# Attention softmax normalisation deferred to the merge stage, with V hi and lo stacked in one matmul and background work re-paced

A Trainium2 kernel in Tile, reviewed for correctness before it was run.

## The reference

~~~python
import jax, jax.numpy as jnp
from jax import lax
import numpy as np
D_MODEL = 1024
BATCH = 1
SEQ = 1024
DEPTH = 1
DEC_BATCH = 1
DEC_SEQ = 64
PAST_LEN = 128
CHUNK = 64
N_HEADS = 8
N_KV_HEADS = 2
HEAD_DIM = 64
GROUP = N_HEADS // N_KV_HEADS
IDX_HEADS = 8
IDX_DIM = 64
TOPK_MAX = 256
Q_BLOCK = 128
CONV_CH = 512
CONV_WIDTH = 31
D_FF = 2816
ROPE_THETA = 10000.0
EPS = 1e-6
Q_COLS = N_HEADS * HEAD_DIM
KV_COLS = N_KV_HEADS * HEAD_DIM
IDXQ_COLS = IDX_HEADS * IDX_DIM
GATE_COLS = 2 * D_MODEL
SPLIT_SIZES = (Q_COLS, KV_COLS, KV_COLS, IDXQ_COLS, IDX_DIM, IDX_HEADS, 2 * CONV_CH, GATE_COLS)
IN_COLS = sum(SPLIT_SIZES)
kernel_name = "dsa_conformer_gated_streaming_step"
def _rms(x, g):
    x32 = x.astype(jnp.float32)
    y = x32 * lax.rsqrt(jnp.mean(x32 * x32, axis=-1, keepdims=True) + EPS)
    return (y * g.astype(jnp.float32)).astype(x.dtype)
def _layernorm(x, g, b):
    x32 = x.astype(jnp.float32)
    mu = jnp.mean(x32, axis=-1, keepdims=True)
    var = jnp.mean(jnp.square(x32 - mu), axis=-1, keepdims=True)
    y = (x32 - mu) * lax.rsqrt(var + EPS)
    return (y * g.astype(jnp.float32) + b.astype(jnp.float32)).astype(x.dtype)
def _rope(x, pos):
    d = x.shape[-1]
    inv = ROPE_THETA ** (-jnp.arange(0, d, 2, dtype=jnp.float32) / d)
    ang = pos.astype(jnp.float32)[:, None] * inv[None, :]
    cos = jnp.cos(ang)[None, :, None, :]
    sin = jnp.sin(ang)[None, :, None, :]
    x32 = x.astype(jnp.float32)
    x1, x2 = x32[..., : d // 2], x32[..., d // 2:]
    out = jnp.concatenate([x1 * cos - x2 * sin, x2 * cos + x1 * sin], axis=-1)
    return out.astype(x.dtype)
def _swiglu(x, g, w_in, w_out):
    a, b = jnp.split(_rms(x, g) @ w_in, 2, axis=-1)
    return (jax.nn.silu(a) * b) @ w_out
def _dsa_attention(q, k, v, q_idx, k_idx, w_idx, q_pos):
    B, T = q.shape[0], q.shape[1]
    L = k.shape[1]
    top = min(TOPK_MAX, L // 4)
    qb = min(Q_BLOCK, T)
    nb = T // qb
    key_pos = jnp.arange(L, dtype=jnp.int32)
    def blocks(a):
        return jnp.moveaxis(a.reshape((B, nb, qb) + a.shape[2:]), 1, 0)
    def one_block(args):
        qq, qi, wi, pos = args
        limit = (pos // CHUNK + 1) * CHUNK
        admissible = key_pos[None, :] < limit[:, None]
        s = jnp.einsum('bqhd,bsd->bqhs', qi, k_idx).astype(jnp.float32)
        score = jnp.einsum('bqh,bqhs->bqs', wi.astype(jnp.float32), jax.nn.relu(s))
        score = jnp.where(admissible[None], score, -jnp.inf)
        _, sel = lax.top_k(score, top)
        valid = sel < limit[None, :, None]
        kg = jax.vmap(lambda kb, ib: kb[ib])(k, sel)
        vg = jax.vmap(lambda vb, ib: vb[ib])(v, sel)
        qg = qq.reshape(B, qb, N_KV_HEADS, GROUP, HEAD_DIM)
        logits = jnp.einsum('bqcgd,bqncd->bqcgn', qg, kg).astype(jnp.float32) * (HEAD_DIM ** -0.5)
        logits = jnp.where(valid[:, :, None, None, :], logits, -jnp.inf)
        p = jax.nn.softmax(logits, axis=-1).astype(vg.dtype)
        o = jnp.einsum('bqcgn,bqncd->bqcgd', p, vg)
        return o.reshape(B, qb, N_HEADS * HEAD_DIM)
    out = lax.map(one_block, (blocks(q), blocks(q_idx), blocks(w_idx), q_pos.reshape(nb, qb)))
    return jnp.moveaxis(out, 0, 1).reshape(B, T, N_HEADS * HEAD_DIM)
def _layer(x, past_k, past_v, past_idx_k, past_conv,
           ffn1_norm, ffn1_w_in, ffn1_w_out, mix_norm, w_in, b_gate,
           conv_w, conv_b, conv_ln_g, conv_ln_b, conv_w_out, attn_w_out, w_out,
           ffn2_norm, ffn2_w_in, ffn2_w_out):
    B, T, _ = x.shape
    P = past_k.shape[1]
    pos = P + jnp.arange(T, dtype=jnp.int32)
    h = x + 0.5 * _swiglu(x, ffn1_norm, ffn1_w_in, ffn1_w_out)
    u = _rms(h, mix_norm)
    z = u @ w_in
    points = np.cumsum(SPLIT_SIZES)[:-1].tolist()
    q, k, v, qi, ki, wi, conv_in, gate = jnp.split(z, points, axis=-1)
    q = _rope(q.reshape(B, T, N_HEADS, HEAD_DIM), pos)
    k = _rope(k.reshape(B, T, N_KV_HEADS, HEAD_DIM), pos)
    v = v.reshape(B, T, N_KV_HEADS, HEAD_DIM)
    qi = _rope(qi.reshape(B, T, IDX_HEADS, IDX_DIM), pos)
    ki = _rope(ki.reshape(B, T, 1, IDX_DIM), pos)[:, :, 0]
    wi = wi * (IDX_HEADS ** -0.5)
    k_all = jnp.concatenate([past_k, k], axis=1)
    v_all = jnp.concatenate([past_v, v], axis=1)
    ki_all = jnp.concatenate([past_idx_k, ki], axis=1)
    attn = _dsa_attention(q, k_all, v_all, qi, ki_all, wi, pos)
    ca, cb = jnp.split(conv_in, 2, axis=-1)
    c = ca * jax.nn.sigmoid(cb)
    c_pad = jnp.concatenate([past_conv, c], axis=1)
    dc = lax.conv_general_dilated(c_pad, conv_w[:, None, :], window_strides=(1,), padding='VALID',
                                  dimension_numbers=('NWC', 'WIO', 'NWC'),
                                  feature_group_count=CONV_CH) + conv_b
    conv_out = jax.nn.silu(_layernorm(dc, conv_ln_g, conv_ln_b)) @ conv_w_out
    g_a, g_c = jnp.split(jax.nn.sigmoid(gate + b_gate), 2, axis=-1)
    merged = g_a * (attn @ attn_w_out) + g_c * conv_out
    h = h + merged @ w_out
    h = h + 0.5 * _swiglu(h, ffn2_norm, ffn2_w_in, ffn2_w_out)
    return h, k, v, ki, c_pad[:, -(CONV_WIDTH - 1):]
def setup_inputs(seed: int = 0) -> dict:
    key = jax.random.key(seed)
    ks = jax.random.split(key, 32)
    f32 = jnp.float32
    def nrm(i, shape, scale):
        return jax.random.normal(ks[i], shape, f32) * scale
    def gain(i, shape):
        return 1.0 + 0.02 * jax.random.normal(ks[i], shape, f32)
    return {
        "x_prompt": nrm(0, (BATCH, SEQ, D_MODEL), 1.0),
        "x_sample": nrm(1, (DEC_BATCH, DEC_SEQ, D_MODEL), 1.0),
        "cache_k": nrm(2, (DEPTH, DEC_BATCH, PAST_LEN, N_KV_HEADS, HEAD_DIM), 1.0),
        "cache_v": nrm(3, (DEPTH, DEC_BATCH, PAST_LEN, N_KV_HEADS, HEAD_DIM), 1.0),
        "cache_idx_k": nrm(4, (DEPTH, DEC_BATCH, PAST_LEN, IDX_DIM), 1.0),
        "state_conv": nrm(5, (DEPTH, DEC_BATCH, CONV_WIDTH - 1, CONV_CH), 0.5),
        "ffn1_norm": gain(6, (DEPTH, D_MODEL)),
        "ffn1_w_in": nrm(7, (DEPTH, D_MODEL, 2 * D_FF), D_MODEL ** -0.5),
        "ffn1_w_out": nrm(8, (DEPTH, D_FF, D_MODEL), D_FF ** -0.5),
        "mix_norm": gain(9, (DEPTH, D_MODEL)),
        "w_in": nrm(10, (DEPTH, D_MODEL, IN_COLS), D_MODEL ** -0.5),
        "b_gate": nrm(11, (DEPTH, GATE_COLS), 0.01),
        "conv_w": nrm(12, (DEPTH, CONV_WIDTH, CONV_CH), CONV_WIDTH ** -0.5),
        "conv_b": nrm(13, (DEPTH, CONV_CH), 0.01),
        "conv_ln_g": gain(14, (DEPTH, CONV_CH)),
        "conv_ln_b": nrm(15, (DEPTH, CONV_CH), 0.01),
        "conv_w_out": nrm(16, (DEPTH, CONV_CH, D_MODEL), CONV_CH ** -0.5),
        "attn_w_out": nrm(17, (DEPTH, Q_COLS, D_MODEL), Q_COLS ** -0.5),
        "w_out": nrm(18, (DEPTH, D_MODEL, D_MODEL), D_MODEL ** -0.5),
        "ffn2_norm": gain(19, (DEPTH, D_MODEL)),
        "ffn2_w_in": nrm(20, (DEPTH, D_MODEL, 2 * D_FF), D_MODEL ** -0.5),
        "ffn2_w_out": nrm(21, (DEPTH, D_FF, D_MODEL), D_FF ** -0.5),
        "final_norm": gain(22, (D_MODEL,)),
    }
def reference(x_prompt, x_sample, cache_k, cache_v, cache_idx_k, state_conv,
              ffn1_norm, ffn1_w_in, ffn1_w_out, mix_norm, w_in, b_gate,
              conv_w, conv_b, conv_ln_g, conv_ln_b, conv_w_out, attn_w_out, w_out,
              ffn2_norm, ffn2_w_in, ffn2_w_out, final_norm):
    hp, hs = x_prompt, x_sample
    Bp = x_prompt.shape[0]
    dt = x_prompt.dtype
    kp_l, vp_l, ip_l, cp_l = [], [], [], []
    ks_l, vs_l, is_l, cs_l = [], [], [], []
    for l in range(DEPTH):
        w = (ffn1_norm[l], ffn1_w_in[l], ffn1_w_out[l], mix_norm[l], w_in[l], b_gate[l],
             conv_w[l], conv_b[l], conv_ln_g[l], conv_ln_b[l], conv_w_out[l], attn_w_out[l], w_out[l],
             ffn2_norm[l], ffn2_w_in[l], ffn2_w_out[l])
        hp, kp, vp, ip, cp = _layer(
            hp,
            jnp.zeros((Bp, 0, N_KV_HEADS, HEAD_DIM), dt),
            jnp.zeros((Bp, 0, N_KV_HEADS, HEAD_DIM), dt),
            jnp.zeros((Bp, 0, IDX_DIM), dt),
            jnp.zeros((Bp, CONV_WIDTH - 1, CONV_CH), dt),
            *w)
        hs, ks_, vs_, is_, cs_ = _layer(hs, cache_k[l], cache_v[l], cache_idx_k[l], state_conv[l], *w)
        kp_l.append(kp); vp_l.append(vp); ip_l.append(ip); cp_l.append(cp)
        ks_l.append(ks_); vs_l.append(vs_); is_l.append(is_); cs_l.append(cs_)
    y_prompt = _rms(hp, final_norm)
    y_sample = _rms(hs, final_norm)
    return (y_prompt, y_sample,
            jnp.stack(kp_l), jnp.stack(vp_l), jnp.stack(ip_l), jnp.stack(cp_l),
            jnp.stack(ks_l), jnp.stack(vs_l), jnp.stack(is_l), jnp.stack(cs_l))
_drawn_inputs = setup_inputs
def setup_inputs(seed=0):
    import zlib
    import numpy as np
    out = dict(_drawn_inputs(seed))
    spreads = {}
    factors = {'ffn1_norm': 3.551,
     'b_gate': 8.0,
     'conv_b': 8.0,
     'conv_ln_g': 29.845,
     'conv_ln_b': 56.545,
     'ffn2_norm': 7.493,
     'final_norm': 7.973,
     'cache_k': 2.774}
    for name, (base, spread) in spreads.items():
        noise = np.random.default_rng([zlib.crc32(name.encode()), seed]).standard_normal(out[name].shape)
        drawn = base * np.exp(spread * noise) if base else spread * noise
        out[name] = __import__('jax').numpy.asarray(drawn.astype(out[name].dtype))
    for name, factor in factors.items():
        out[name] = (out[name] * factor).astype(out[name].dtype)
    return out
~~~

## The kernel before

This version passed the check below.

Parts that the change does not touch are left out, as marked.

~~~python
from contextlib import ExitStack
from itertools import chain
from statistics import NormalDist
import numpy as np
import concourse.bass as bass
import concourse.tile as tile
from concourse import mybir
F32 = mybir.dt.float32
F32R = mybir.dt.float32r
BF16 = mybir.dt.bfloat16
I32 = mybir.dt.int32
I16 = mybir.dt.int16
U16 = mybir.dt.uint16
AF = mybir.ActivationFunctionType
ALU = mybir.AluOpType
AX = mybir.AxisListType
P = 128
D = 1024
KT = 8
FF = 2816
SEQ = 1024
SMP = 64
PAST = 128
T = SEQ + SMP
CHUNKS = [(0, 364), (364, 362), (726, 362)]
WMAX = 364
HW = 272
GROUPS = [4, 4, 4, 3, 3, 4]
LEAD = 3
NRAW = 3
AHEAD, LAG = 2, 2
SC = 'PV'
RB = 2
MB = 2
PSLOTS = (0, 1, 2, 3, 4)
EPS = 1e-6
WAHEAD = 4000
NPART = 6
NOPEN = 3
RAHEAD = 200
PAHEAD = 60
TORD = (8, 5, 6, 7, 4, 3, 2, 1, 0)
NLG, NPT = 3, 2
GPRE = 8
ROUNDS = 6
STOP = float(2 ** 126)
LOW = -1e36
MS = lambda nc: set()
FILL = {7: 1, 6: 1, 8: 2, 5: 1, 4: 1, 3: 2, 2: 2, 1: 2, 0: 2}
THI = 6000
NEG = -(2.0 ** 100)
TOP_P = 256
TOP_S = (PAST + SMP) // 4
CW = 31
KCOLS = SEQ + PAST + SMP
PAR = {}
# ... lines 57 to 61 left out
NPAR = _o
STILES = [(128 * i, 128, 0, 128 * (i + 1), TOP_P) for i in range(2, 8)]
STILES.append((SEQ, SMP, SEQ, PAST + SMP, TOP_S))
YOFF = []
_o = 0
# ... lines 67 to 69 left out
YCOLS = _o
NT = len(STILES)
SORD = (5, 4, 3, 2, 1, 0, 6)
ATILES = [(128 * i, 128, 0, 128 * (i + 1)) for i in range(8)] + [(SEQ, SMP, SEQ, PAST + SMP)]
BOFF = []
# ... lines 75 to 78 left out
BCOLS = _o
# ... lines 80 to 82 left out
def search_table():
    nd = NormalDist()
    t = np.zeros((P, 14, NT), np.float32)
    for n, (t0, rows, k0, L, top_) in enumerate(STILES):
        for half in range(2):
            r = slice(64 * half, 64 * half + 64)
            A = L - 64 * (1 - half) * (rows == P)
            z = nd.inv_cdf(1 - (top_ - 4) / A)
            t[r, 0, n], t[r, 1, n] = z, 1 / (A * nd.pdf(z))
        t[:, 2:6, n] = top_ - 3.9, top_, 1 / L, NEG * (L - top_)
    t[:, 6:] = np.tile(np.arange(8) - 3.4, NT).reshape(8, NT)
    return t.reshape(P, -1)
class Kern:
    def __init__(self, tc, a):
# ... lines 97 to 100 left out
        self.turn = 0
        self.weng = tc.nc.gpsimd
    def pool(self, es, name, bufs=1, side="left", space=None):
        kw = {"name": name, "bufs": bufs}
        if space is not None:
            kw["space"] = space
        else:
            kw["side"] = side
        return es.enter_context(self.tc.tile_pool(**kw))
    def wload(self, off, n):
        nc = self.nc
        raw = self.wraw.tile([P, 1024], F32, name="raw", tag="raw")
        hi = self.wsp.tile([P, 1024], F32R, name="whi", tag="whi")
        lo = self.wsp.tile([P, 1024], F32R, name="wlo", tag="wlo")
        with self.tc.high_priority(WAHEAD):
            nc.sync.dma_start(raw[:, :n], self.a["wf"][off:off + P * n].rearrange("(p n) -> p n", p=P))
            nc.scalar.activation(hi[:, :n], raw[:, :n], AF.Copy)
            self.weng.tensor_tensor(lo[:, :n], raw[:, :n], hi[:, :n], op=ALU.subtract)
        return hi, lo
    def w(self, n=1024):
# ... lines 121 to 123 left out
    def woff(self, n=1024):
        o = self.off
        self.off += P * n
        return o
    def mm3(self, out, wh, wl, xh, xl, first, last):
        t = self.nc.tensor
        t.matmul(out, wh, xh, start=first, stop=False)
        t.matmul(out, wh, xl, start=False, stop=False)
        t.matmul(out, wl, xh, start=False, stop=last)
    def proj(self, out, wt, xh, xl, nk, o0=0):
        wh, wl = wt
        for k in range(nk):
            o = o0 + k * P
            self.mm3(out, wh[:, o:o + P], wl[:, o:o + P], xh(k), xl(k), k == 0, k == nk - 1)
    def psum(self):
        return self.ps.tile([P, 512], F32, name="ps", tag="ps")
    def split(self, hi, lo, x, eng=None):
        nc = self.nc
        nc.scalar.activation(hi, x, AF.Copy)
        (eng or nc.vector).tensor_tensor(lo, x, hi, op=ALU.subtract)
    def blocks(self, w):
        return [min(b, w - P) for b in range(0, w, P)]
    def colsum(self, tiles, w):
        ps = self.psum()
# ... lines 148 to 160 left out
    def rsqrt(self, src, scale, tmp):
        nc = self.nc
        n = src.shape[1]
        v, t, r = (tmp.tile([P, 4], F32, name=f"r{x}", tag=f"r{x}", bufs=4)[:, :n] for x in "vty")
# ... lines 165 to 173 left out
    def stats(self, h, t0, w, tmp, res):
        nc = self.nc
        acc = tmp.tile([P, HW], F32, name="acc", tag="acc", bufs=2)[:, :w]
# ... lines 177 to 190 left out
    def apply(self, h, t0, w, par, y, out, tmp, bank=lambda k: False):
        with self.tc.high_priority(PAHEAD):
            r = self.spread(y, w)
        for k in range(KT):
            with self.tc.high_priority(PAHEAD):
                x = self.psum()[:, :w] if bank(k) else tmp.tile([P, HW], F32, name="t", tag="t")[:, :w]
# ... lines 197 to 200 left out
    def new_act(self):
        xh = self.act.tile([P, KT, WMAX], F32R, name="xh", tag="xh")
        xl = self.act.tile([P, KT, WMAX], F32R, name="xl", tag="xl")
        return xh, xl
    def xtiles(self):
        return [self.act.tile([P, T], F32R, name="x", tag="x") for _ in range(14)]
    def xop(self, o):
        return (x.rearrange("p (k w) -> p k w", k=4) for x in self.X[2 * o:2 * o + 2])
    def prep(self, h, s, par, ys, tmp):
# ... lines 210 to 212 left out
        self.X = self.xtiles()
        def put(o, i, x, eng):
            xh, xl = self.xop(o)
            self.split(xh[:, i, :], xl[:, i, :], x, eng)
        V, G = nc.vector, nc.gpsimd
# ... lines 218 to 232 left out
        for i in range(4):
            with self.tc.high_priority(PAHEAD):
                x12, t3, t2 = (self.psum()[:, :HW] for _ in range(3))
                x22 = tmp.tile([P, HW], F32, name="t", tag="t")
# ... lines 237 to 249 left out
    def wops(self, offs, a11=True):
        nc = self.nc
        res = [None] * 7
        with self.tc.high_priority(WAHEAD):
            ra, rb = (self.wraw.tile([P, 1024], F32, name="raw", tag="raw") for _ in range(2))
# ... lines 255 to 259 left out
            s = [self.wsum.tile([P, 512], F32, name="s", tag="s") if i % 2 else self.psum() for i in range(4)]
            def put(o, x):
                t = self.wpart.tile([P, 1024], F32R, name="wp", tag="wp")
# ... lines 263 to 274 left out
    def halves(self, raw):
        hi = self.wsp.tile([P, 1024], F32R, name="whi", tag="whi")
        lo = self.wsp.tile([P, 1024], F32R, name="wlo", tag="wlo")
# ... lines 278 to 292 left out
    def up(self, w, gp, tp, lead=None):
# ... lines 294 to 297 left out
        u3 = tp.tile([P, HW], F32, name="u3", tag="u3", bufs=2)
# ... lines 299 to 307 left out
        g = gp.tile([P, 2 * HW], F32R, name="gh", tag="gh"), gp.tile([P, 2 * HW], F32R, name="gl", tag="gl")
        c = self.product(w[5], 5)
        v(c, u3, c, op=ALU.add)
        v(c, sa, c, op=ALU.mult)
        self.split(g[0][:, :HW], g[1][:, :HW], c)
        c = self.product(w[6], 6)
        v(c, u2, c, op=ALU.add)
        nc.scalar.activation(c, c, AF.Silu)
        v(c, c22, c, op=ALU.mult)
        self.split(g[0][:, HW:], g[1][:, HW:], c)
        return g
    def ffn_offs(self):
        return [([(self.woff(), self.woff()) for _ in range(G)], [self.woff(2 * G * P) for _ in range(4)])
                for G in GROUPS]
    def ffn(self, h, s, offs, gp, tp, steps, tail, lead=0, ready=(), last=False):
        nc = self.nc
        for gi, (wi, wo) in enumerate(offs):
            G = len(wi)
# ... lines 326 to 328 left out
            for j in range(n):
                with self.tc.high_priority(WAHEAD):
                    ra = self.wraw.tile([P, 1024], F32, name="raw", tag="raw")
                    nc.sync.dma_start(ra, self.a["wf"][wi[j][0]:wi[j][0] + P * 1024].rearrange("(p n) -> p n", p=P))
                    w = self.halves(ra)
                t = gp.tile([P, 2 * HW], F32, name="gf", tag="gh")
# ... lines 335 to 344 left out
            def part(dm, c, p, js):
                wh, wl = wu[dm // per]
                b = slice(c * HW, c * HW + HW)
                for j in js:
                    o = ((dm % per) * G + j) * P
                    self.mm3(p, wh[:, o:o + P], wl[:, o:o + P], gs[j][0][:, b], gs[j][1][:, b], j == 0, j == G - 1)
            def ph2(tiles, n, then):
                ps = {}
                for i, (dm, c) in enumerate(tiles):
# ... lines 354 to 370 left out
                    then(dm, c)
            if gi < len(offs) - 1 or not last:
                ph2([(dm, c) for dm in range(KT) for c in (0, 1)], NOPEN,
                    (lambda dm, c: c and next(steps, None)) if gi < len(offs) - 1 else tail)
            else:
                for c in (0, 1):
                    wu.clear()
                    ph2([(dm, c) for dm in range(KT)], 0 if c else NOPEN, tail)
    def run(self):
        tc, nc, a = self.tc, self.nc, self.a
        PS = bass.MemoryType.PSUM
        with ExitStack() as top:
            dram = top.enter_context(tc.tile_pool(name="scratch", bufs=1, space=bass.MemoryType.DRAM))
            d_h = dram.tile([P, KT * T], F32, name="d_h")
            d_q = dram.tile([2, 256, T], F32, name="d_q")
            d_qi = dram.tile([2, 256, T], F32, name="d_qi")
            d_k = dram.tile([2, P, KCOLS], F32, name="d_k")
            d_v = dram.tile([P, 10, P], F32, name="d_v")
            d_c = dram.tile([4, P, 1148], F32, name="d_c")
            d_dc = dram.tile([4, P, 1118], F32, name="d_dc")
            d_g = dram.tile([16, P, T], F32, name="d_g")
            d_mp = dram.tile([8, P, T], F32, name="d_mp")
            d_at = dram.tile([512, T], F32, name="d_at")
            cst = self.pool(top, "cst")
            edge = self.pool(top, "edge", side="right").tile([P, 24], F32, name="edge")
            nc.gpsimd.memset(edge, 0.0)
            self.ones = cst.tile([P, P], F32, name="ones")
            nc.gpsimd.memset(self.ones, 1.0)
            self.par = cst.tile([P, 192], F32, name="par")[:, :NPAR]
            nc.sync.dma_start(self.par, a["par"])
            ident = self.ident = cst.tile([P, P], F32, name="ident")
            nc.sync.dma_start(ident, a["ident"])
            hb = cst.tile([P, 32], F32, name="hb")
            for n_, o_, w_ in (("bgate", 0, 16), ("lnb", 16, 4)):
                q0 = PAR[n_][0]
                nc.vector.tensor_scalar(hb[:, o_:o_ + w_], self.par[:, q0:q0 + w_], 0.5, None, op0=ALU.mult)
            wq = cst.tile([P, 12, 8], F32, name="wq")
# ... lines 408 to 416 left out
            self.spare = self.act.tile([P, 8, HW], F32, name="spare", tag="spare", bufs=1)
            U = []
            def u_apply(h, t0, y, tp):
                if not U:
                    U.extend(self.xtiles())
                    t = self.act.tile([P, 2, T], F32R, name="u", tag="spare", bufs=1)
                    U.extend((t[:, 0, :], t[:, 1, :]))
                t = slice(t0, t0 + HW)
                yield from self.apply(h, t0, HW, "mix", y,
                                      lambda k, x: self.split(U[k][:, t], U[KT + k][:, t], x,
                                                              nc.vector if k % 2 else nc.gpsimd),
                                      tp, lambda k: k % 2)
            ps_es = ExitStack()
            self.ps = self.pool(ps_es, "ps8", 8, space=PS)
            ff = ExitStack()
            h = self.pool(ff, "h1", 1, side="right").tile([P, KT, T], F32, name="h")
# ... lines 433 to 453 left out
            def tail_a(dm, c):
                if c == 0 and dm in PSLOTS:
                    next(pb, None)
            self.ffn(h, 0, offs, gp, tp, chain(pa, ss[2], ss[3]), tail_a, LEAD, pa)
# ... lines 458 to 460 left out
            def tail_b(dm, c):
                if c == 0:
                    if dm == 0:
                        ua.append(chain(*(u_apply(h, i * HW, yu[i], tp) for i in (0, 1))))
                    next(ua[0], None)
                if c == 1 and dm == 2:
                    run(su[2])
                    ua.append(u_apply(h, 2 * HW, yu[2], tp))
                if c == 1 and dm > 3:
                    next(ua[1])
                next(su[2 + c])
            self.ffn(h, 1, offs, gp, tp, chain(su[0], su[1]), tail_b, last=True)
            nc.sync.dma_start(d_h[:, :, 2 * HW:], h[:, :, 2 * HW:])
            def last_u():
# ... lines 475 to 479 left out
            def uproj(wt, c):
                w = CHUNKS[c][1]
                t = slice(CHUNKS[c][0], CHUNKS[c][0] + w)
                p = self.psum()[:, :w]
                self.proj(p, wt, lambda k: U[k][:, t], lambda k: U[KT + k][:, t], KT)
                return p
            def tables(es):
                tb = self.pool(es, "tab", 1)
                cos = tb.tile([P, T], F32, name="cos")
                sin = tb.tile([P, T], F32, name="sin")
# ... lines 490 to 492 left out
            def rope(tb, pa, pb, c, dst, keep=None):
# ... lines 494 to 496 left out
                m = [rp.tile([P, WMAX], F32, name=f"m{i}", tag=f"m{i}", bufs=MB)[:, :w] for i in range(2)]
                o = rp.tile([P, 2, WMAX], F32, name="ro", tag="ro", bufs=RB)
# ... lines 499 to 523 left out
            def conv_in(t, ep, steps=iter(())):
                wb, wa = self.w(), self.w()
                for cs in ((0, 1), (2,)):
                    sgs = {}
                    for c in cs:
                        w = CHUNKS[c][1]
                        sgs[c] = ep.tile([P, WMAX], F32, name="sg", tag="sg", bufs=3)[:, :w]
# ... lines 531 to 548 left out
            with ExitStack() as es:
                ep = self.pool(es, "evict0", 1)
                zpad = ep.tile([P, 30], F32, name="zpad", tag="zpad")
# ... lines 552 to 563 left out
            bias = bp.tile([P, BCOLS], BF16, name="bias")
# ... lines 565 to 569 left out
            Y = kp.tile([P, YCOLS], F32, name="Y")
            def conv(t, dve):
                x = "d" if dve else "p"
                if dve:
                    for s0, w in ((0, 374), (374, 372), (746, 372)):
                        ci = cvp_.tile([P, 589], F32, name="ci", tag="ci" + x)[:, :w + 30]
                        nc.sync.dma_start(ci, d_c[t, :, s0:s0 + w + 30])
                        ac = lgi.tile([P, 512], F32, name="acc", tag="lgi")[:, :w]
# ... lines 578 to 582 left out
                        co = cvp_.tile([P, 559], F32, name="ac", tag="ac" + x)[:, :w]
# ... lines 584 to 586 left out
                for s0 in (0, 559):
                    ci = cvp_.tile([P, 589], F32, name="ci", tag="ci" + x)
                    nc.sync.dma_start(ci, d_c[t, :, s0:s0 + 589])
                    ac = cvp_.tile([P, 559], F32, name="ac", tag="ac" + x)
                    nc.scalar.activation(ac, ci[:, 0:559], AF.Identity, scale=par("convw", t * CW),
                                         bias=par("convb", t))
                    for j in range(1, CW):
                        pd = cvp_.tile([P, 559], F32, name="pd", tag="pd", bufs=2)
# ... lines 595 to 597 left out
            def load_q(pool, src, t0, rows, qpool=None, qb=2, n=1280):
                raw = pool.tile([P, n], F32, name="raw2", tag="raw2", bufs=2 if n == 1280 else 1)[:, 0:1024]
# ... lines 600 to 603 left out
                qt = (qpool or pool).tile([P, 8, P], F32R, name="qt", tag="qt", bufs=qb)[:, :, :rows]
# ... lines 605 to 607 left out
            def load_k(pool, r0, name, tmp=None):
                kh = pool.tile([P, KCOLS], F32R, name=f"kh{name}")
                kl = pool.tile([P, KCOLS], F32R, name=f"kl{name}")
                raw = (tmp or pool).tile([P, 1280], F32, name="raw2", tag="raw2", bufs=1 if tmp else 2)[:, 0:KCOLS]
# ... lines 612 to 621 left out
            with ExitStack() as es:
                r1 = self.pool(es, "rope1", 1, side="right")
                wz = r1.tile([8, T], F32, name="wz")
                ck = r1.tile([P, 2, PAST], F32, name="ck")
                nc.sync.dma_start(ck, a["ckT"].rearrange("a p c -> p a c"))
                nc.sync.dma_start(d_k[:, :, SEQ:SEQ + PAST].rearrange("a p c -> p a c"), ck)
                cv = r1.tile([P, P], F32, name="cv")
# ... lines 629 to 647 left out
            vT = r2.tile([P, T], F32, name="vT")
# ... lines 649 to 654 left out
            F = kp.tile([P, YCOLS], F32, name="F")
            small = lambda n, w=NT: kp.tile([P, w], F32, name=n)
# ... lines 657 to 659 left out
            best = kp.tile([P, NT, 8], F32, name="best")
            flags = kp.tile([P, 32], F32, name="flags")
            turned = kp.tile([P, 32], F32, name="turned")
            flag = kp.tile([P, 1], I32, name="flag")
            fill = kp.tile([P, 1], F32, name="fill")
# ... lines 665 to 669 left out
            zt = kp.tile([P, 14 * NT], F32, name="zt")
# ... lines 671 to 680 left out
            for n in SORD:
# ... lines 682 to 685 left out
                for hd in range(8):
                    nb = 2 if L > 512 else 1
                    pw = L // nb
                    for b in range(nb):
                        o = lgi.tile([P, 512], F32, name="lgi", tag="lgi")[:rows, :pw]
# ... lines 691 to 707 left out
            for c, (c0, w) in enumerate(CHUNKS):
                pv = uproj(wt, c)
                nc.scalar.activation(vT[:, c0:c0 + w], pv, AF.Copy)
            nc.sync.dma_start(a["vo"], vT)
            for b0, nb in ((0, 4), (4, 4), (8, 1)):
                vs = r2.tile([P, 4, P], F32, name="vs", tag="vs")
                pt = self.psum()
                rows = P if b0 < 8 else SMP
                for i in range(nb):
                    t0 = (b0 + i) * P
                    nc.tensor.transpose(pt[:rows, i * P:(i + 1) * P], vT[:, t0:t0 + rows], ident)
                bo = b0 if b0 < 8 else 9
                nc.scalar.activation(vs[:rows, 0:nb, :], pt[:rows, 0:nb * P].rearrange("p (b d) -> p b d", b=nb), AF.Copy)
                nc.sync.dma_start(d_v[:rows, bo:bo + nb, :], vs[:rows, 0:nb, :])
            r2s.close()
            conv_in(1, ep)
            conv(1, False)
            conv_in(2, ep)
            conv(2, False)
            rope_pairs(tb, d_q)
            tbs.close()
            akv = ExitStack()
            ak = self.pool(akv, "akv", 1)
            hi = tc.high_priority(THI)
            hi.__enter__()
            v = nc.vector
            bank = lgi.tile([P, 512], F32, name="srch", tag="lgi")
# ... lines 735 to 751 left out
            def count(n, out):
                rows, y0, L = rows_of(n)
                v.tensor_scalar(out, Y[:rows, y0:y0 + L], thr[:rows, n:n + 1], 0.0,
                                op0=ALU.is_ge, op1=ALU.add, accum_out=cnt[:rows, n:n + 1])
            for r in range(ROUNDS - 1):
                for n in range(NT):
# ... lines 758 to 762 left out
                if r:
                    v.scalar_tensor_tensor(slope, was, 0.001, over, op0=ALU.add, op1=ALU.subtract)
                    v.reciprocal(slope, slope)
                    v.tensor_tensor(slope, slope, step, op=ALU.mult)
                    v.tensor_scalar(slope, slope, 0.25, 4.0, op0=ALU.max, op1=ALU.min)
                    v.tensor_tensor(step, exc, slope, op=ALU.mult)
                else:
# ... lines 770 to 773 left out
            for n in range(NT):
# ... lines 775 to 777 left out
                v.scalar_tensor_tensor(f, spare(n), -STOP, Y[:rows, y0:y0 + L], op0=ALU.mult, op1=ALU.add)
                v.max(best[:rows, n, :], f)
            v.tensor_tensor(gate, goal, cnt, op=ALU.subtract)
            v.tensor_tensor(rank, gate.rearrange("p (n o) -> p n o", o=1).to_broadcast([P, NT, 8]),
                            zt[:, 6 * NT:].rearrange("p (n o) -> p n o", o=8), op=ALU.is_gt)
            v.tensor_scalar(rank, rank, 2 * STOP, -STOP, op0=ALU.mult, op1=ALU.add)
            for n in range(NT):
                rows, y0, L = rows_of(n)
                f = F[:rows, y0:y0 + L]
                v.tensor_tensor(best[:rows, n, :], best[:rows, n, :], rank[:rows, n, :], op=ALU.min)
                v.match_replace(f, best[:rows, n, :], f, -STOP)
            def mask(n, f):
                rows, y0, L = rows_of(n)
                v.scalar_tensor_tensor(spare(n), f[:rows, y0:y0 + L], 10 * LOW, fill[:rows].to_broadcast([rows, L]),
                                       op0=ALU.is_gt, op1=ALU.mult, accum_out=seen[:rows, n:n + 1])
            for n in range(NT):
                mask(n, F)
            v.tensor_tensor(gate, seen, expect, op=ALU.not_equal)
            v.tensor_reduce(flags[:, 0:1], gate, axis=AX.X, op=ALU.max)
            v.transpose(turned, flags)
            v.tensor_reduce(flag, turned, axis=AX.X, op=ALU.max)
            odd = [v.value_load(flag[q:q + 1, 0:1], min_val=0, max_val=1) for q in range(0, P, 32)]
            with tc.If(odd[0] + odd[1] + odd[2] + odd[3] > 0):
                for n in range(NT):
                    rows, y0, L = rows_of(n)
                    f = Y[:rows, y0:y0 + L]
                    for _ in range(STILES[n][4] // 8):
                        v.max(best[:rows, n, :], f)
                        v.match_replace(f, best[:rows, n, :], f, -STOP)
                    mask(n, Y)
            hi.__exit__(None, None, None)
            K = [load_k(ak, 32 + 32 * g, str(g)) for g in range(2)]
            vt = ak.tile([P, 2, 10, P], F32R, name="vt")
            raw = ak.tile([P, 1280], F32, name="raw2", tag="raw2", bufs=2).rearrange("p (b d) -> p b d", d=P)
            nc.sync.dma_start(raw[:, 0:9, :], d_v[:, 0:9, :])
            nc.sync.dma_start(raw[:SMP, 9, :], d_v[:SMP, 9, :])
            self.split(vt[:, 0, 0:9, :], vt[:, 1, 0:9, :], raw[:, 0:9, :])
            self.split(vt[:SMP, 0, 9, :], vt[:SMP, 1, 9, :], raw[:SMP, 9, :])
            AORD = TORD
            qts = {AORD[0]: load_q(ak, d_q, *ATILES[AORD[0]][:2], qb=1)}
            gorder = [(m, self.woff()) for m in (*range(8, 16), *range(8))]
            def gates(ms, pool):
                for m, off in ms:
                    wt = self.wload(off, 1024)
                    for c, (c0, w) in enumerate(CHUNKS):
                        p = uproj(wt, c)
                        sg = pool.tile([P, WMAX], F32, name="sg", tag="sg", bufs=3)[:, :w]
                        nc.scalar.activation(sg, p, AF.Tanh, bias=hb[:, m:m + 1], scale=0.5)
                        nc.scalar.dma_start(d_g[m, :, c0:c0 + w], sg)
                        yield
            run(gates(gorder[:GPRE], ep))
            low.close()
            cvs.close()
            ps_es.close()
            at_es = ExitStack()
            ap_ = self.pool(at_es, "attn", 1)
            lgp = self.pool(at_es, "lg", NLG, space=PS)
            psf = self.pool(at_es, "psf", 7 - NLG - NPT, space=PS)
            psa = self.pool(at_es, "psa", NPT, space=PS)
            pvp = self.pool(at_es, "pv", 1, space=PS)
            h = {}
            class Pair:
                def __init__(u, i, hp_):
                    u.i, u.h0, u.g = i, 2 * hp_, hp_ // 2
                    u.t0, u.rows, u.k0, u.L = ATILES[i]
                    u.blocks = [(b, 128 * b, 128) for b in range(u.L // 128)] if i < 8 else \
                        [(8, 0, 128), (9, 128, SMP)]
                    u.slots = [u.blocks[b:b + 2] for b in range(0, len(u.blocks), 2)]
            def soft(u):
                rows, L = u.rows, u.L
                if u.h0 == 0 and u.i not in qts:
                    qts[u.i] = load_q(ak, d_q, u.t0, rows, (ak, ap_)[AORD.index(u.i) % 2], 1)
                qt = qts[u.i]
                nb = 2 if L > 512 else 1
                pw = L // nb
                mb = ap_.tile([P, 8, 2], F32, name="mb", tag="mb", bufs=AHEAD + 1)[:, 0:2, :]
                mx = ap_.tile([P, 2], F32, name="mx", tag="mx", bufs=AHEAD + 1)
                sm = ap_.tile([P, 2], F32, name="sm", tag="sm", bufs=AHEAD + 1)
                u.pr = []
                kh, kl = K[u.g]
                for hh in range(2):
                    p = ap_.tile([P, 1024], F32, name="pr", tag="pr", bufs=2 * AHEAD + 2)[:rows, :L]
                    u.pr.append(p)
                    q = qt[:, u.h0 + hh, :rows]
                    for b in range(nb):
                        o = lgp.tile([P, 512], F32, name="lg", tag="lg")[:rows, :pw]
                        ks = u.k0 + b * pw
                        nc.tensor.matmul(o, q, kh[:, ks:ks + pw], start=True, stop=False)
                        nc.tensor.matmul(o, q, kl[:, ks:ks + pw], start=False, stop=True)
                        bo = BOFF[u.i] + b * pw
                        nc.vector.tensor_tensor_reduce(p[:, b * pw:(b + 1) * pw], o, bias[:rows, bo:bo + pw],
                                                       1.0, -3e38, op0=ALU.add, op1=ALU.max,
                                                       accum_out=mb[:rows, hh, b:b + 1])
                        if (hh, b) == (1, nb - 1):
                            mm = mb[:rows, :, 0]
                            if nb == 2:
                                nc.vector.tensor_tensor(mx[:rows, :], mm, mb[:rows, :, 1], op=ALU.max)
                                mm = mx[:rows, :]
                            nc.vector.tensor_scalar(mx[:rows, :], mm, -0.125, None, op0=ALU.mult)
                            for e in range(2):
                                nc.scalar.activation(u.pr[e], u.pr[e], AF.Exp, bias=mx[:rows, e:e + 1],
                                                     scale=0.125, accum_out=sm[:rows, e:e + 1])
                            nc.vector.reciprocal(sm[:rows, :], sm[:rows, :])
                            for e in range(2):
                                {'P': nc.gpsimd, 'V': nc.vector}[SC[e]].tensor_scalar(u.pr[e], u.pr[e], sm[:rows, e:e + 1], None, op0=ALU.mult)
                        yield
            def turn(u, slot):
                pt = psa.tile([P, 512], F32, name="pt", tag="pt")
                r = u.rows
                for s_, (vb, kk, kn) in enumerate(slot):
                    for hh in range(2):
                        o = (2 * s_ + hh) * r
                        nc.tensor.transpose(pt[:kn, o:o + r], u.pr[hh][:, kk:kk + kn], ident[:r, :r])
                ph = ap_.tile([P, 512], F32R, name="ph", tag="ph", bufs=LAG + 1)
                pl = ap_.tile([P, 512], F32R, name="pl", tag="pl", bufs=LAG + 1)
                if len({kn for _, _, kn in slot}) == 1:
                    n = 2 * r * len(slot)
                    self.split(ph[:, :n], pl[:, :n], pt[:, :n])
                else:
                    for s_, (vb, kk, kn) in enumerate(slot):
                        c = slice(2 * r * s_, 2 * r * s_ + 2 * r)
                        self.split(ph[:kn, c], pl[:kn, c], pt[:kn, c])
                return ph, pl
            def values(u, slot, ph, pl):
                first, last = slot[0] is u.blocks[0], slot[-1] is u.blocks[-1]
                n = 2 * u.rows
                if first:
                    u.pv = pvp.tile([P, 512], F32, name="pv", tag="pv")[:64, 0:n]
                for s_, (vb, kk, kn) in enumerate(slot):
                    vh = vt[:kn, 0, vb, 64 * u.g:64 * u.g + 64]
                    vl = vt[:kn, 1, vb, 64 * u.g:64 * u.g + 64]
                    c = slice(n * s_, n * s_ + n)
                    self.mm3(u.pv, vh, vl, ph[:kn, c], pl[:kn, c], first and s_ == 0, last and s_ == len(slot) - 1)
                if last:
                    if u.h0 == 6:
                        done.add(u.i)
                    oh = ap_.tile([64, 256], F32, name="oh", tag="oh", bufs=2)[:, :n]
                    nc.scalar.activation(oh, u.pv, AF.Copy)
                    nc.scalar.dma_start(
                        d_at[64 * u.h0:64 * u.h0 + 128, u.t0:u.t0 + u.rows].rearrange("(h d) c -> d h c", d=64),
                        oh.rearrange("d (h c) -> d h c", h=2))
            def attention(units, fill):
                ahead = [soft(u) for u in units]
                for a in ahead[:AHEAD]:
                    run(a)
                late = []
                for n, u in enumerate(units):
                    nxt = ahead[n + AHEAD] if n + AHEAD < len(units) else iter(())
                    for slot in u.slots:
                        t = turn(u, slot)
                        next(nxt, None)
                        if len(late) == LAG:
                            values(*late.pop(0))
                        late.append((u, slot, *t))
                        fill(units, n)
                    run(nxt)
                for v in late:
                    values(*v)
            wc = [self.woff() for i in range(4)]
            C = {}
            def norm(c, lp_):
                c0, w = CHUNKS[c]
                wd = w if c < 2 else w + 30
                x = lp_.tile([P, 4, 392], F32, name="lx", tag="lx")[:, :, :wd]
                s = lp_.tile([P, 4, 392], F32, name="ls", tag="ls")[:, :, :wd]
# ... lines 943 to 945 left out
                mu = lp_.tile([P, 4], F32, name="mu", tag="mu", bufs=2)
# ... lines 947 to 961 left out
                ch = lp_.tile([P, 4, WMAX], F32R, name="ch", tag="ch", bufs=2)
                cl = lp_.tile([P, 4, WMAX], F32R, name="cl", tag="cl", bufs=2)
                C[c] = ch, cl
                for t in range(4):
                    nc.vector.scalar_tensor_tensor(x[:, t, :], x[:, t, :], par("lng", t), r,
                                                   op0=ALU.mult, op1=ALU.mult)
                    nc.scalar.activation(s[:, t, :], x[:, t, :], AF.Tanh, bias=hb[:, 16 + t:17 + t], scale=0.5)
                    nc.vector.scalar_tensor_tensor(s[:, t, :], x[:, t, :], par("lnb", t), s[:, t, :],
                                                   op0=ALU.add, op1=ALU.mult)
# ... lines 971 to 973 left out
                    for a0, a1, sh in parts:
                        self.split(ch[:, t, a0:a1], cl[:, t, a0:a1], x[:, t, a0 + sh:a1 + sh],
                                   nc.vector if t % 2 else nc.gpsimd)
                yield
            def conv_out(c, lp_):
                c0, w = CHUNKS[c]
                ch, cl = C[c]
                for m in range(8):
# ... lines 982 to 985 left out
                    gc = lp_.tile([P, WMAX], F32, name="gc", tag="gc", bufs=2)[:, :w]
# ... lines 987 to 992 left out
            M = {}
            def merge(c, mp_):
                c0, w = CHUNKS[c]
                mh, ml = M[c] = self.new_act()
                ah = mp_.tile([P, 4, WMAX], F32R, name="ah", tag="ah")[:, :, :w]
                al = mp_.tile([P, 4, WMAX], F32R, name="al", tag="al")[:, :, :w]
                for k in range(4):
                    ar = mp_.tile([P, WMAX], F32, name="ar", tag="ar", bufs=2)[:, :w]
                    nc.sync.dma_start(ar, d_at[k * P:(k + 1) * P, c0:c0 + w])
                    self.split(ah[:, k, :], al[:, k, :], ar, nc.gpsimd if k % 2 else nc.vector)
                yield
                for m in range(8):
                    if m % 2 == 0:
                        wt = self.wload(wa[m // 2], 1024)
                    ga = mp_.tile([P, WMAX], F32, name="ga", tag="ga", bufs=2)[:, :w]
                    nc.sync.dma_start(ga, d_g[m, :, c0:c0 + w])
                    mpt = mp_.tile([P, WMAX], F32, name="mpt", tag="mpt", bufs=2)[:, :w]
                    nc.sync.dma_start(mpt, d_mp[m, :, c0:c0 + w])
                    p = self.psum()[:, :w]
                    self.proj(p, wt, lambda k: ah[:, k, :], lambda k: al[:, k, :], 4, (m % 2) * 512)
                    nc.vector.scalar_tensor_tensor(ga, ga, 1.0, p, op0=ALU.add, op1=ALU.mult)
                    nc.vector.scalar_tensor_tensor(ga, mpt, 0.5, ga, op0=ALU.mult, op1=ALU.add)
                    self.split(mh[:, m, :w], ml[:, m, :w], ga)
                    yield
            def wout(c, row):
# ... lines 1018 to 1027 left out
            def h_dram(pool):
                def row(m, c0, w):
                    x = pool.tile([P, WMAX], F32, name="hr", tag="hr", bufs=2)[:, :w]
# ... lines 1031 to 1033 left out
            ORD = (2, 1, 0)
# ... lines 1035 to 1051 left out
            def background():
                yield from gates(gorder[GPRE:], ak)
                act_es.close()
                with ExitStack() as es:
# ... lines 1056 to 1061 left out
                for c in (2, 1):
# ... lines 1063 to 1066 left out
                    if c == 2:
                        yield from wout(c, h_dram(self.mp))
            units = [Pair(i, hp_) for i in AORD for hp_ in range(4)]
            done = set()
            def ready(c):
                c0, w = CHUNKS[c]
                return all(i in done for i, (t0, rows, k0, L) in enumerate(ATILES) if t0 < c0 + w and t0 + rows > c0)
            bg = background()
            def fill(units, n):
                u = units[n]
                for _ in range(FILL[u.i]):
                    next(bg, None)
            with (tc.manual_schedule(engines=MS(nc)) if MS(nc) else ExitStack()):
                attention(units, fill)
            run(bg)
            mp_ = self.mp
            at_es.close()
            akv.close()
            mid.close()
            self.ps = self.pool(top, "ps8b", 8, space=PS)
            h = self.pool(top, "h2", 1).tile([P, KT, T], F32, name="h")
            for c0, w in CHUNKS[::-1]:
# ... lines 1089 to 1094 left out
            for _ in wout(1, row):
                next(ss[3], None)
            for _ in merge(0, mp_):
                next(rest, None)
            mg_es.close()
            self.act = self.pool(top, "act3", 14)
            self.spare = self.act.tile([P, 8, HW], F32, name="spare", tag="spare", bufs=1)
# ... lines 1102 to 1119 left out
            def tail_c(dm, c):
                if c == 0 and dm in PSLOTS:
                    next(pb, None)
            def finals():
# ... lines 1124 to 1127 left out
            def tail_d(dm, c):
                next(sf[2 + c])
                if c == 1 and dm == 2:
                    run(sf[2])
                    ua.append(final(2))
                if c == 1 and dm > 3:
                    next(ua[-1])
            self.ffn(h, 1, offs, gp, tp, chain(ss[0], ss[1]), tail_c)
            run(pb)
            self.ffn(h, 0, offs, gp, tp, finals(), tail_d, last=True)
            run(sf[3])
            run(ua[-1])
# ... lines 1140 to 1158 left out
def layout(ins):
# ... lines 1160 to 1163 left out
    Q, K_, V_, QI, KI, WI, CA, CB, GA = 0, 512, 640, 768, 1280, 1344, 1352, 1864, 2376
# ... lines 1165 to 1198 left out
    cs = np.concatenate([np.tile(np.cos(ang), (4, 1)), np.tile(np.sin(ang), (4, 1))], 1).astype(np.float32)
# ... lines 1200 to 1214 left out
OUTS = {"y": (P, KT * T), "ko": (2, P, T), "vo": (P, T), "co": (4, P, 60)}
# ... lines 1216 to 1229 left out
def kernel(**ins):
# ... lines 1231 to 1235 left out
    for k, v in arrays.items():
        a[k] = nc.dram_tensor(k, v.shape, mybir.dt.from_np(v.dtype), kind="ExternalInput").ap()
    for k, sh in OUTS.items():
        a[k] = nc.dram_tensor(k, sh, F32, kind="ExternalOutput").ap()
# ... lines 1240 to 1244 left out
~~~

## The change

The change removes the per-element softmax scaling from the attention loop. Each head keeps unnormalised exponentials, and the reciprocal row sums go through a small DRAM tensor `d_rs` and are applied in `merge`. The hi and lo halves of V sit side by side, so a single 128-column stationary operand yields both partial products and two matmuls replace three; `merge` adds the halves. The running minimum of the negated logits is chained through the reduce, and the background pacing becomes fractional with one more gate computed early.

~~~diff
--- before.py
+++ after.py
@@ -28,9 +28,8 @@
 GROUPS = [4, 4, 4, 3, 3, 4]
 LEAD = 3
 NRAW = 3
 AHEAD, LAG = 2, 2
-SC = 'PV'
 RB = 2
 MB = 2
 PSLOTS = (0, 1, 2, 3, 4)
 EPS = 1e-6
@@ -40,14 +39,14 @@
 RAHEAD = 200
 PAHEAD = 60
 TORD = (8, 5, 6, 7, 4, 3, 2, 1, 0)
 NLG, NPT = 3, 2
-GPRE = 8
+GPRE = 9
 ROUNDS = 6
 STOP = float(2 ** 126)
 LOW = -1e36
 MS = lambda nc: set()
-FILL = {7: 1, 6: 1, 8: 2, 5: 1, 4: 1, 3: 2, 2: 2, 1: 2, 0: 2}
+FILL = {8: 1, 5: 0.6, 6: 0.6, 7: 0.8, 4: 1.2, 3: 2, 2: 2, 1: 3, 0: 3}
 THI = 6000
 NEG = -(2.0 ** 100)
 TOP_P = 256
 TOP_S = (PAST + SMP) // 4
@@ -389,9 +388,10 @@
             d_c = dram.tile([4, P, 1148], F32, name="d_c")
             d_dc = dram.tile([4, P, 1118], F32, name="d_dc")
             d_g = dram.tile([16, P, T], F32, name="d_g")
             d_mp = dram.tile([8, P, T], F32, name="d_mp")
-            d_at = dram.tile([512, T], F32, name="d_at")
+            d_at = dram.tile([8, P, T], F32, name="d_at")
+            d_rs = dram.tile([8, T], F32, name="d_rs")
             cst = self.pool(top, "cst")
             edge = self.pool(top, "edge", side="right").tile([P, 24], F32, name="edge")
             nc.gpsimd.memset(edge, 0.0)
             self.ones = cst.tile([P, P], F32, name="ones")
@@ -806,14 +806,15 @@
                         v.match_replace(f, best[:rows, n, :], f, -STOP)
                     mask(n, Y)
             hi.__exit__(None, None, None)
             K = [load_k(ak, 32 + 32 * g, str(g)) for g in range(2)]
-            vt = ak.tile([P, 2, 10, P], F32R, name="vt")
+            vt = ak.tile([P, 10, 2, 2, 64], F32R, name="vt")
             raw = ak.tile([P, 1280], F32, name="raw2", tag="raw2", bufs=2).rearrange("p (b d) -> p b d", d=P)
             nc.sync.dma_start(raw[:, 0:9, :], d_v[:, 0:9, :])
             nc.sync.dma_start(raw[:SMP, 9, :], d_v[:SMP, 9, :])
-            self.split(vt[:, 0, 0:9, :], vt[:, 1, 0:9, :], raw[:, 0:9, :])
-            self.split(vt[:SMP, 0, 9, :], vt[:SMP, 1, 9, :], raw[:SMP, 9, :])
+            for g in range(2):
+                for r, b in ((P, slice(0, 9)), (SMP, slice(9, 10))):
+                    self.split(vt[:r, b, g, 0, :], vt[:r, b, g, 1, :], raw[:r, b, 64 * g:64 * g + 64])
             AORD = TORD
             qts = {AORD[0]: load_q(ak, d_q, *ATILES[AORD[0]][:2], qb=1)}
             gorder = [(m, self.woff()) for m in (*range(8, 16), *range(8))]
             def gates(ms, pool):
@@ -830,11 +831,11 @@
             cvs.close()
             ps_es.close()
             at_es = ExitStack()
             ap_ = self.pool(at_es, "attn", 1)
-            lgp = self.pool(at_es, "lg", NLG, space=PS)
             psf = self.pool(at_es, "psf", 7 - NLG - NPT, space=PS)
             psa = self.pool(at_es, "psa", NPT, space=PS)
+            lgp = self.pool(at_es, "lg", NLG, space=PS)
             pvp = self.pool(at_es, "pv", 1, space=PS)
             h = {}
             class Pair:
                 def __init__(u, i, hp_):
@@ -849,11 +850,13 @@
                     qts[u.i] = load_q(ak, d_q, u.t0, rows, (ak, ap_)[AORD.index(u.i) % 2], 1)
                 qt = qts[u.i]
                 nb = 2 if L > 512 else 1
                 pw = L // nb
-                mb = ap_.tile([P, 8, 2], F32, name="mb", tag="mb", bufs=AHEAD + 1)[:, 0:2, :]
-                mx = ap_.tile([P, 2], F32, name="mx", tag="mx", bufs=AHEAD + 1)
+                mn = ap_.tile([P, 2, 2], F32, name="mn", tag="mn", bufs=AHEAD + 1)
                 sm = ap_.tile([P, 2], F32, name="sm", tag="sm", bufs=AHEAD + 1)
+                if u.h0 == 0:
+                    rss[u.i] = ap_.tile([P, 8], F32, name="rs", tag="rs", bufs=2)
+                rs = rss[u.i][:rows]
                 u.pr = []
                 kh, kl = K[u.g]
                 for hh in range(2):
                     p = ap_.tile([P, 1024], F32, name="pr", tag="pr", bufs=2 * AHEAD + 2)[:rows, :L]
@@ -864,23 +867,16 @@
                         ks = u.k0 + b * pw
                         nc.tensor.matmul(o, q, kh[:, ks:ks + pw], start=True, stop=False)
                         nc.tensor.matmul(o, q, kl[:, ks:ks + pw], start=False, stop=True)
                         bo = BOFF[u.i] + b * pw
-                        nc.vector.tensor_tensor_reduce(p[:, b * pw:(b + 1) * pw], o, bias[:rows, bo:bo + pw],
-                                                       1.0, -3e38, op0=ALU.add, op1=ALU.max,
-                                                       accum_out=mb[:rows, hh, b:b + 1])
-                        if (hh, b) == (1, nb - 1):
-                            mm = mb[:rows, :, 0]
-                            if nb == 2:
-                                nc.vector.tensor_tensor(mx[:rows, :], mm, mb[:rows, :, 1], op=ALU.max)
-                                mm = mx[:rows, :]
-                            nc.vector.tensor_scalar(mx[:rows, :], mm, -0.125, None, op0=ALU.mult)
-                            for e in range(2):
-                                nc.scalar.activation(u.pr[e], u.pr[e], AF.Exp, bias=mx[:rows, e:e + 1],
-                                                     scale=0.125, accum_out=sm[:rows, e:e + 1])
-                            nc.vector.reciprocal(sm[:rows, :], sm[:rows, :])
-                            for e in range(2):
-                                {'P': nc.gpsimd, 'V': nc.vector}[SC[e]].tensor_scalar(u.pr[e], u.pr[e], sm[:rows, e:e + 1], None, op0=ALU.mult)
+                        nc.vector.tensor_tensor_reduce(p[:, b * pw:(b + 1) * pw], o, bias[:rows, bo:bo + pw], -0.125,
+                                                       mn[:rows, hh, 0:1] if b else 3e38,
+                                                       op0=ALU.add, op1=ALU.min, accum_out=mn[:rows, hh, b:b + 1])
+                        if b == nb - 1:
+                            nc.scalar.activation(p, p, AF.Exp, bias=mn[:rows, hh, b:b + 1], scale=-1.0,
+                                                 accum_out=sm[:rows, hh:hh + 1])
+                            if hh:
+                                nc.vector.reciprocal(rs[:, u.h0:u.h0 + 2], sm[:rows, :])
                         yield
             def turn(u, slot):
                 pt = psa.tile([P, 512], F32, name="pt", tag="pt")
                 r = u.rows
@@ -897,26 +893,32 @@
                     for s_, (vb, kk, kn) in enumerate(slot):
                         c = slice(2 * r * s_, 2 * r * s_ + 2 * r)
                         self.split(ph[:kn, c], pl[:kn, c], pt[:kn, c])
                 return ph, pl
+            rss = {}
             def values(u, slot, ph, pl):
                 first, last = slot[0] is u.blocks[0], slot[-1] is u.blocks[-1]
                 n = 2 * u.rows
                 if first:
-                    u.pv = pvp.tile([P, 512], F32, name="pv", tag="pv")[:64, 0:n]
+                    u.pv = pvp.tile([P, 512], F32, name="pv", tag="pv")[:, 0:n]
                 for s_, (vb, kk, kn) in enumerate(slot):
-                    vh = vt[:kn, 0, vb, 64 * u.g:64 * u.g + 64]
-                    vl = vt[:kn, 1, vb, 64 * u.g:64 * u.g + 64]
                     c = slice(n * s_, n * s_ + n)
-                    self.mm3(u.pv, vh, vl, ph[:kn, c], pl[:kn, c], first and s_ == 0, last and s_ == len(slot) - 1)
+                    vv = vt[:kn, vb, u.g, :, :].rearrange("p a d -> p (a d)")
+                    nc.tensor.matmul(u.pv, vv, ph[:kn, c], start=first and s_ == 0, stop=False)
+                    nc.tensor.matmul(u.pv, vv, pl[:kn, c], start=False, stop=last and s_ == len(slot) - 1)
                 if last:
                     if u.h0 == 6:
                         done.add(u.i)
-                    oh = ap_.tile([64, 256], F32, name="oh", tag="oh", bufs=2)[:, :n]
+                        pt = psa.tile([P, 512], F32, name="pt", tag="pt")[:8, :u.rows]
+                        nc.tensor.transpose(pt, rss[u.i][:u.rows], ident[:u.rows, :u.rows])
+                        rt = ap_.tile([8, P], F32, name="rt8", tag="rt8", bufs=2)[:, :u.rows]
+                        nc.scalar.activation(rt, pt, AF.Copy)
+                        nc.scalar.dma_start(d_rs[:, u.t0:u.t0 + u.rows], rt)
+                    oh = ap_.tile([P, 256], F32, name="oh", tag="oh", bufs=4)[:, :n]
                     nc.scalar.activation(oh, u.pv, AF.Copy)
                     nc.scalar.dma_start(
-                        d_at[64 * u.h0:64 * u.h0 + 128, u.t0:u.t0 + u.rows].rearrange("(h d) c -> d h c", d=64),
-                        oh.rearrange("d (h c) -> d h c", h=2))
+                        d_at[u.h0:u.h0 + 2, :, u.t0:u.t0 + u.rows].rearrange("h p c -> p h c"),
+                        oh.rearrange("p (h c) -> p h c", h=2))
             def attention(units, fill):
                 ahead = [soft(u) for u in units]
                 for a in ahead[:AHEAD]:
                     run(a)
@@ -995,12 +997,21 @@
                 c0, w = CHUNKS[c]
                 mh, ml = M[c] = self.new_act()
                 ah = mp_.tile([P, 4, WMAX], F32R, name="ah", tag="ah")[:, :, :w]
                 al = mp_.tile([P, 4, WMAX], F32R, name="al", tag="al")[:, :, :w]
+                rs = mp_.tile([P, 4, WMAX], F32, name="rw", tag="rw")[:, :, :w]
+                for e in range(2):
+                    nc.sync.dma_start(rs[64 * e:64 * e + 64],
+                                      d_rs.rearrange("(k e) c -> e k c", e=2)[e:e + 1, :, c0:c0 + w].to_broadcast([64, 4, w]))
                 for k in range(4):
-                    ar = mp_.tile([P, WMAX], F32, name="ar", tag="ar", bufs=2)[:, :w]
-                    nc.sync.dma_start(ar, d_at[k * P:(k + 1) * P, c0:c0 + w])
-                    self.split(ah[:, k, :], al[:, k, :], ar, nc.gpsimd if k % 2 else nc.vector)
+                    ar = mp_.tile([P, 2, WMAX], F32, name="ar", tag="ar", bufs=2)[:, :, :w]
+                    for e in range(2):
+                        nc.sync.dma_start(ar[64 * e:64 * e + 64],
+                                          d_at[2 * k + e, :, c0:c0 + w].rearrange("(a d) c -> d a c", a=2))
+                    eng = nc.gpsimd if k % 2 else nc.vector
+                    eng.tensor_tensor(ar[:, 0, :], ar[:, 0, :], ar[:, 1, :], op=ALU.add)
+                    eng.tensor_tensor(ar[:, 0, :], ar[:, 0, :], rs[:, k, :], op=ALU.mult)
+                    self.split(ah[:, k, :], al[:, k, :], ar[:, 0, :], eng)
                 yield
                 for m in range(8):
                     if m % 2 == 0:
                         wt = self.wload(wa[m // 2], 1024)
@@ -1071,11 +1082,13 @@
             def ready(c):
                 c0, w = CHUNKS[c]
                 return all(i in done for i, (t0, rows, k0, L) in enumerate(ATILES) if t0 < c0 + w and t0 + rows > c0)
             bg = background()
+            due = [0]
             def fill(units, n):
-                u = units[n]
-                for _ in range(FILL[u.i]):
+                due[0] += FILL[units[n].i]
+                while due[0] >= 1:
+                    due[0] -= 1
                     next(bg, None)
             with (tc.manual_schedule(engines=MS(nc)) if MS(nc) else ExitStack()):
                 attention(units, fill)
             run(bg)
~~~

## The check

The check is the build for the chip, then a run in the instruction-level simulator with its race detector on. The run must end, and the outputs must be finite and agree with the reference within bounds. The ways it can end:

A. it passes
B. a data race: two accesses to the same memory (SBUF, PSUM or DRAM) that nothing orders, a PSUM bank conflict among them
C. a semaphore race: a wait that different increments can meet, or an increment or clear that is not ordered with a wait and can change what the wait sees
D. deadlock or hang: instructions wait on each other for ever, whether the build finds the cycle, the simulator stops, or the run times out
E. NaN or inf turns up in an output or on the way
F. wrong values: finite, but they differ from the reference by more than the check allows
G. a read of memory that was never written or still holds another tile's data, or an access out of bounds
H. the build refuses the kernel: no space, an operand or instruction that the hardware rules do not allow, or a check of the builder such as low-precision accumulation
I. the chip stops the program with an error

## The review, before the run

**Softmax algebra.** `tensor_tensor_reduce` now uses scale -0.125, `op1=ALU.min` and initial value 3e38. If the result is `(o + bias) * scale`, then p = -0.125·s, `mn` = -0.125·max, and `Exp` with `scale=-1.0, bias=mn` gives exp(0.125·(s - max)). Masked entries are about 1.6e29 in p, so their exponential is 0. If scale applied to `o` alone, or the reduction came before the scale, the result would be wrong. The old scale of 1.0 does not settle this. The second half passes `mn[:rows, hh, 0:1]` as the initial value and writes column 1, so there is no self-overlap. It relies on the builder accepting a per-partition initial value.

**V layout.** `vt[:kn, vb, u.g, :, :]` flattens to 128 contiguous columns, 64 hi then 64 lo. PSUM partitions 0–63 get vh·(ph+pl) and 64–127 get vl·(ph+pl). `start` is set only on the first matmul of the first slot and `stop` only on the last. All 128 partitions are written before `oh` copies them. Block 9 uses only 64 rows, and those rows are written.

**Head and partition mapping.** `d_at[u.h0:u.h0+2]` stores head, partition, column. `merge` loads head 2k+e into partitions 64e to 64e+63 with `a` as hi/lo, matching the old row order. `d_rs` viewed as `"(k e) c -> e k c"` picks the same head, and the broadcast gives [64, 4, w] on both sides.

**`rs` lifetime.** There are two buffers, one tile per row block, allocated when `h0 == 0`. The third allocation occurs in unit 4k+6. The transpose reading block k's tile is emitted with the final `values` of unit 4k+3. Even with one slot per unit and `LAG` 2, that is emitted at unit 4k+5. All eight columns are written by then, since `soft` runs two units ahead.

**PSUM.** psf 2 + psa 2 + lg 3 + pv 1 = 8 banks. The extra `pt` in `values` comes from psa. It is drained by a ScalarE copy that depends on no later PE work, so no slot cycle forms.

**DRAM ordering.** `done.add` precedes the `d_rs` and `d_at` stores, but the same call emits them before `fill` can advance the background. Both are tracked DRAM tiles. Chunk 2 needs blocks 5 to 8 and chunk 1 needs 2 to 5; `ready` tests these ranges.

**Pacing.** The old rates give 112 background steps and the new about 104. Counting 8 yields for `wout`, the old version would have reached `merge(2)` near step 70 and `merge(1)` near 89, while block 2 finished near 96. The hidden code therefore must wait on `ready`. The new schedule is later for chunk 2, and any leftovers would run in `run(bg)`. `GPRE = 9` only moves one gate; the weight offsets follow `gorder` unchanged.

**Merge arithmetic.** The add and multiply run on the same engine as the split's subtract, with all operands starting at partition 0. `rw` has one buffer, rewritten per merge under tracked dependencies.

**Space.** The attention pool grows about 3 KB per partition: `oh` +2 KB, `rt8` 1 KB and small tiles. The merge pool grows 5824 + 2912 = 8736 bytes. The early activation pool, about 69.6 KB, is closed before merge. My estimate fits, but several pools' buffer counts are hidden.

**Numerics.** Exponentials are at most 1 and row sums at least about 1. The vl·pl term is now included, so accuracy does not drop.

The least trusted place is the `tensor_tensor_reduce` call with its negative scale and pointer initial value. Merge-phase SBUF space is next.

Chances: A 71%, B 3%, C 1%, D 3%, E 3%, F 6%, G 2%, H 10%, I 1%.

Forecast: A

## The result

The version passed the check. It also gave the right result on a Trainium2 chip.

## Which parts matter

Each of these was run through the same check:

- the change without its part at lines 914 to 1077 (from `oh = ap_.tile([64, 256], F32, name="oh", tag="oh", bufs=2)[:, :n]`) of the kernel before: was refused by the build ("AssertionError: activation partition size mismatch: AP[0] has 64 partitions, AP[1] has 128 partitions /   line 1226, in build: Kern(tc, a).run() /   line 1077, in run: attention(units, fill)")

## Why

**The softmax sign flip.** `tensor_tensor_reduce` now takes scale `-0.125`, `op1=ALU.min` and 3e38 or a column of `mn` as its initial value. The right result needs the scale to act on the sum of logits and bias. Then p is -0.125 times the masked logit, the minimum is -0.125 times the maximum, and `scale=-1.0` in the `Exp` restores the sign. The old code added the bias to the logits and then exponentiated them, so masked entries had to be negative. Had -0.125 reached only `o`, those entries would have kept their sign, set the minimum of their row and taken its softmax weight: finite but wrong (not run). The pass decides this reading; no printed line states it.

**The chained minimum.** The second half starts from `mn[:rows, hh, 0:1] if b else 3e38` and writes column `b`. The `Exp` bias reads `mn[:rows, hh, b:b + 1]`, so a row block with `nb` equal to 1 reads column 0. A fixed column 1 would read a value never written whenever L is at most 512 (not run).

**Stacked V.** `vv` is 128 adjacent columns, hi and then lo. Both matmuls write the same 128 partitions of `u.pv`. `start` is set only on the first matmul of the unit, and each unit has the bank to itself. The Trainium skill's PSUM page says that such a start clears the written bits of the whole bank on the quadrants it covers. A start on every block would have discarded earlier sums (not run).

**Widths that go together.** The run with lines 914 to 1077 left out kept the 128-partition `u.pv` but restored the 64-partition `oh`, and the build refused the copy. It stopped there, so it says nothing about the merge or pacing parts of that group.

**Deferred scaling.** `reciprocal(rs[:, u.h0:u.h0 + 2], sm[:rows, :])` runs only at `hh` equal to 1, when both sums exist. `soft` runs two units ahead, so all eight columns are written before the `h0 == 6` unit transposes them. The `rs` tile of row block k+2 is first reached in unit trip 4k+6. The transpose of block k is emitted at the latest in trip 4k+5, so two buffers are enough.

**Partition order.** `merge` loads head 2k+e into partitions 64e to 64e+63, and `d_rs.rearrange("(k e) c -> e k c", e=2)` picks the same head. Swapping k and e there would give finite but wrong scales (not run).

**PSUM slots.** The extra `pt` shares the two `psa` slots with `turn`. Its slot is freed by the split of an older slot, which precedes it in code order on both ScalarE and VectorE, so no wait points forward. The banks are 2 + 2 + 3 + 1 = 8.

**Pacing against stores.** By the end of block 7 the old rates gave 52 background steps, 24 of them gates. The new rates give about 33, with 21 gates. By the end of block 2 the figures are 96 and about 80. Past the gates the new background is therefore behind the old one at both points, and it is still behind two slots later, when `LAG` lets the last stores of those blocks be emitted (76 old, about 65 new after block 2). So the two in-loop merges come no earlier relative to the `d_at` and `d_rs` stores they need.

**Not settled.** How the background uses `ready` is not visible. Nothing shown isolates the effect of `GPRE = 9`, the reordered PSUM pools or the larger `oh` count. No timing is shown.

## On a chip

This version gave the right result on a Trainium2 chip, so nothing stays open for that run. In general, the chained `mn` operand is a same-engine read after write, and the Trainium skill's VectorE page reports that a [P,1] `tensor_reduce` result used as the very next VectorE op's scalar is read stale on the chip without a semaphore; here Tile tracks the dependency and supplies any wait.

## The review in hindsight

The forecast was right. The deciding steps were the trace of the sign through reduce and `Exp`, the head and partition mapping from `d_at` into `merge`, and the count that puts the `rs` transpose at unit 4k+5 before reuse at 4k+6. It named the negative scale and the per-partition initial value as least trusted. That was fair, since no printed line fixes the order of scale and add.

One step could not be confirmed: "The hidden code therefore must wait on `ready`." It may well be true, but it rested on a position of `merge(1)`, near 89, that was reached from `merge(2)` "near step 70" and counted through lines that are not printed. Comparing steps past the gates at the end of block 7 (28 old, about 12 new) and of block 2 (72 old, about 59 new) answers whether the merges moved ahead of their stores without that count, because the old version passed.

## What to carry to other kernels

When a matmul output grows in partitions, follow every tile that evacuates it: the run with the old 64-partition `oh` was refused at the copy. When normalisation is moved to a later stage, check that all columns of the saved factors are written before they are read, and that the later stage picks them in the same head and partition order. When background work is re-paced, count its steps at each point where its inputs become complete and compare with the pacing that passed.
